# A change to a kernel

A Trainium2 kernel in raw Bass. Each change is traced through the code before it is run; then its result is given, and at the end why.

## The inputs

From the reference program:

~~~python
D_MODEL = 2048
BATCH = 1
SEQ = 256
DEPTH = 1
DIFF_HEADS = 8
DIFF_D = 64
NSA_HEADS = 8
NSA_KV = 2
NSA_GROUP = NSA_HEADS // NSA_KV
NSA_DK = 128
NSA_DV = 128
CMP_LEN = 32
CMP_STRIDE = 16
CMP_HIDDEN = 256
SLC_LEN = 64
SLC_TOPK = 16
WINDOW = 512
N_BUCKETS = 32
MAX_DISTANCE = 128
D_FF = 5632
CONV_W = 3
Q_BLOCK = 128
EPS = 1e-6
NEG = -1e30
FORCE = 1e30
TINY = 1e-30
DIFF_QK = DIFF_HEADS * 2 * DIFF_D
DIFF_V = DIFF_HEADS * 2 * DIFF_D
NSA_Q = NSA_HEADS * NSA_DK
NSA_K = NSA_KV * NSA_DK
NSA_V = NSA_KV * NSA_DV
N_GATES = NSA_HEADS * 3
SPLIT_SIZES = (DIFF_QK, DIFF_QK, DIFF_V, NSA_Q, NSA_K, NSA_V, NSA_K, NSA_V, NSA_K, NSA_V, N_GATES)
IN_COLS = 2 * DIFF_QK + DIFF_V + NSA_Q + 3 * (NSA_K + NSA_V) + N_GATES
MIX_WIDTH = DIFF_HEADS * 2 * DIFF_D + NSA_HEADS * NSA_DV
ATTN_WIDTH = D_MODEL // 2
HEAD_DIM = 64
N_Q_HEADS = ATTN_WIDTH // HEAD_DIM
N_KV_HEADS = 2
GROUP = N_Q_HEADS // N_KV_HEADS
KV_WIDTH = N_KV_HEADS * HEAD_DIM
WINDOW_2 = 128
BLOCK = 128
def setup_inputs(seed=0):
    out = dict(first_inputs(seed))
    for name, value in second_inputs(seed + 1).items():
        if name != "x":
            out[name + "_2"] = value
    return out
def setup_inputs(seed=0):
    import zlib
    import numpy as np
    out = dict(_drawn_inputs(seed))
    spreads = {}
    factors = {'lambda_q2': 8.0,
     'cmp_pos_k': 8.0,
     'conv_b': 5.884,
     'rnn_lb_logits_2': 8.0,
     'rnn_norm_gain_2': 3.908}
    for name, (base, spread) in spreads.items():
        noise = np.random.default_rng([zlib.crc32(name.encode()), seed]).standard_normal(out[name].shape)
        drawn = base * np.exp(spread * noise) if base else spread * noise
        out[name] = __import__('jax').numpy.asarray(drawn.astype(out[name].dtype))
    for name, factor in factors.items():
        out[name] = (out[name] * factor).astype(out[name].dtype)
    return out
~~~

## The kernel

This version passes the check below. Parts that the changes do not touch are left out, as marked.

~~~python
import math
import numpy as np
import concourse.bass as bass
from concourse import mybir
from contextlib import ExitStack
F32 = mybir.dt.float32
F32R = mybir.dt.float32r
I32 = mybir.dt.int32
ALU = mybir.AluOpType
ACT = mybir.ActivationFunctionType
AX = mybir.AxisListType
P = 128
D = 2048
S = 256
TT = S // P
KC = D // P
# ... lines 17 to 43 left out
NW = 512
TC = TILE // NW
# ... lines 46 to 51 left out
IN2_BLOCKS += [("tok", C_IR, NW), ("tok", C_IR + NW, NW), ("tok", C_GR, NW), ("tok", C_GR + NW, NW)]
# ... lines 53 to 63 left out
IN1_BLOCKS += [("feat", C_NQ + 256 * i, 256) for i in range(1, 4)] + [("tok", C_DV, NW)]
for _i in range(4):
    IN1_BLOCKS += [("feat", C_DQ + 256 * _i, 256), ("feat", C_DK + 256 * _i, 256)]
IN1_BLOCKS += [("tok", C_DV + NW, NW)]
# ... lines 68 to 83 left out
NORMED = {"out1": 0, "down1b": 1, "out2": 2, "down2b": 3}
HELD = 4
PIECES = 6
LAST = slice(3 * NW, 4 * NW)
LAST_BANK = {"out1": 6, "down1b": 6, "out2": 2, "down2b": 6}
TURN_BANK = {"n2": (2, 3, 4, 5, 6, 7, 2, 3), "n3": (2, 3, 4, 5, 6, 7, 2, 3), "n4": (4, 5, 6, 7, 2, 3, 4, 5)}
# ... lines 90 to 106 left out
def plan():
    out, n, acc, up = {}, 0, 0, 0
    order = [("in1", "mixed", 12, 8), ("out1", "tok", 4, 8),
             ("up1a", "feat", 12, FT), ("down1a", "tok", 4, 12), ("up1b", "feat", 10, FT), ("down1b", "tok", 4, 10),
             ("in2", "mixed", 11, 8), ("out2", "tok", 4, 8),
             ("up2a", "feat", 8, FT), ("down2a", "tok", 4, 16), ("up2b", "feat", 8, FT), ("down2b", "tok", 4, 16)]
    for name, kind, blocks, tiles in order:
        out[name] = Gemm(kind, n, blocks, tiles, up if kind == "feat" else acc, int(name in ("up1b", "down1b", "up2b", "down2b")))
# ... lines 115 to 164 left out
def build(nc, w, out, scratch, roots):
# ... lines 166 to 168 left out
    def ev(name):
        if name not in sems:
            sems[name] = ctx.enter_context(nc.semaphore(name))
        return sems[name]
    with ctx:
# ... lines 174 to 238 left out
        sig_g = sb("sig_g", [P, TT, NW], F32, mixer2)
# ... lines 240 to 256 left out
        def spans_of(e, first=0, heads=HR):
            n = (HR * S) >> e
            at = slice(n // HR * first, n // HR * (first + heads))
# ... lines 260 to 265 left out
        acts = {"n1": act1, "mix1": act1, "n2": actu, "n3": act2, "mix2": act2, "n4": actu}
# ... lines 267 to 269 left out
        both = ExitStack()
# ... lines 271 to 277 left out
        PS = ctx.enter_context(nc.psum_tensor("PS", [P, 8, 512], F32))
# ... lines 279 to 283 left out
        GAIN = {"n1": 0, "n2": 16, "n3": 32, "n4": 48, "attn": 64, "subln": 72, "rnn": 73, "one": 74}
        C_LB = 76
        def gain_of(turn, c):
            if turn == "mix1":
                at = GAIN["subln"] if c < HD else GAIN["one"]
            elif turn == "mix2":
                at = GAIN["attn"] + c if c < 8 else GAIN["rnn"]
            else:
                at = GAIN[turn] + c
            return cols[:, at:at + 1]
        def src_of(turn, t, c):
            if turn == "mix1":
                return DV[:, t, c * P:(c + 1) * P]
            if turn == "mix2":
                return wout[:, t, c * P:(c + 1) * P] if c < 8 else GR[:, t, (c - 8) * P:(c - 7) * P]
            return x[:, t, c * P:(c + 1) * P]
        WT = {"down1a": (w["w_down"][0], 0), "down1b": (w["w_down"][0], 24),
# ... lines 301 to 304 left out
        PAIRS = {"down1a": 2, "down1b": 0, "out2": 2, "down2a": 2, "down2b": 2}
        def width(name, b):
            return NW
        def used(n):
            return n + SPLITS
        def tok_order(eng, name, tile, take, before, defer, extra, ahead, beside=None):
# ... lines 311 to 341 left out
        def place(name, i, b):
            if i is None:
                return b * NW, b, b % 2, width(name, b)
            return i * (2 * NW) + b * NW, i * 2 + b, b, NW
        def span(start, size):
            return slice(start, start + size) if isinstance(start, int) else bass.ds(start, size)
# ... lines 348 to 372 left out
        def in1_tok_dst(k):
            return (VS[:, :, :], VWG[:, :, :], DV[:, :, 0:NW], DV[:, :, NW:2 * NW])[IN1_TOK[k]]
# ... lines 375 to 385 left out
        def tok_dst(k):
            return (KV[:, :, :], IR[:, :, 0:NW], IR[:, :, NW:2 * NW], GR[:, :, 0:NW], GR[:, :, NW:2 * NW])[TOK_NO[k]]
        block = ctx.enter_context(nc.Block())
        @block.sync
        def _(sp):
# ... lines 391 to 421 left out
            for n in range(REGION1_TILES):
# ... lines 423 to 427 left out
                else:
                    b, q = out1_tile(n)
                    chunks, wd, row = TC, NW, (TC * q + 8) % KC
                    src = w["w_out"][0][row * P:(row + TC) * P, b * NW:(b + 1) * NW].rearrange("(c p) n -> p c n", p=P)
# ... lines 432 to 439 left out
            tok("down1b")
# ... lines 441 to 452 left out
            for k in range(PIECES):
                sp.wait_ge(ev("resid"), 3 * PIECES + k + 1)
                t, at = (0, slice(1024 * k, 1024 * k + 1024)) if k < 2 else (1, slice(512 * (k - 2), 512 * (k - 1)))
                sp.dma_start(out[0, t * P:(t + 1) * P, at], x[:, t, at]).then_inc(ev("stored"), 16)
            sp.wait_ge(ev("stored"), 16 * PIECES)
        @block.gpsimd
        def _(pool):
# ... lines 460 to 539 left out
            pool.wait_ge(ev("resid"), 2 * PIECES)
# ... lines 541 to 563 left out
        def _(act):
            def first_tile(name, j):
                n = G[name].first
                act.wait_ge(ev("tile_used"), used(n + j - SPLITS + 1))
                act.wait_ge(ev(f"landed{j}"), 16 * (n // STAGES + 1))
                wd = in2_width(j) if name == "in2" else TILE
                nc.scalar.activation(whi[:, j % SPLITS, 0:wd], stage[:, j, 0:wd], ACT.Copy).then_inc(ev("hi_done"), 1)
            def last_squares(name, sums_of, t):
# ... lines 572 to 579 left out
                src = yacc[:, t, LAST] if sums_of else PS[:, LAST_BANK[name] + t, :]
                to = PS[:, t, :] if sums_of else yacc[:, t, LAST]
                nc.scalar.activation(to, src, ACT.Square, accum_out=parts[:, t, 3:4]).then_inc(ev("part"), 1)
            def passage(name, nxt, turn, nth):
                sums_of = name != "out1" and name != "out2"
                last_squares(name, sums_of, 0)
                for j in range(3):
                    first_tile(nxt, j)
                last_squares(name, sums_of, 1)
                squares_of_x(nth, (0,))
                first_tile(nxt, 3)
                split_turned(turn, range(0, 8), TURN_BANK[turn])
                if nxt == "in2":
                    first_tile(nxt, 4)
                split_turned(turn, range(8, KC), TURN_BANK[turn])
                squares_of_x(nth, (1,))
            def tok(name, dst, before=None, defer=False, beside=None):
                g = G[name]
                junk = PS[:, 4 * (1 - g.turned):4 * (1 - g.turned) + 4, :]
                def tile(i, b, j, n):
                    s = b * g.tiles + j
                    wd = TC * (width(name, b) if i is None else NW)
# ... lines 602 to 626 left out
            def squares_of_x(n, pieces):
                for k in pieces:
                    if n:
                        act.wait_ge(ev("resid"), PIECES * (n - 1) + (1, 2, 4, 6)[k])
                    t, at = k // 2, k % 2
                    half_ = slice(at * 1024, (at + 1) * 1024)
# ... lines 633 to 640 left out
            def split_turned(turn, chunks=range(KC), banks=range(8)):
                for c in chunks:
                    act.wait_ge(ev("turned_" + turn), c // 2 + 1)
                    nc.scalar.activation(acts[turn][:, c, 0:S], PS[:, banks[c // 2], (c % 2) * S:(c % 2 + 1) * S], ACT.Copy,
                                         scale=gain_of(turn, c)).then_inc(ev("acthi_" + turn), 1)
# ... lines 646 to 707 left out
            for h in range(2):
                at = slice(h * (D // 2), (h + 1) * (D // 2))
# ... lines 710 to 713 left out
            for j in range(AHEAD):
                split_turned("n1", range(4 * j, 4 * j + 4))
                act.wait_ge(ev(f"landed{j}"), 16)
                nc.scalar.activation(whi[:, j, :], stage[:, j, :], ACT.Copy).then_inc(ev("hi_done"), 1)
            split_turned("n1", range(12, KC))
# ... lines 719 to 794 left out
            def out1_squares(b, end):
# ... lines 796 to 798 left out
                for t in range(TT):
                    last = nc.scalar.activation(work[:, t * NW:(t + 1) * NW], PS[:, 2 * (b % 2) + 4 * (b // 2) + t, :], ACT.Square,
# ... lines 801 to 853 left out
            tok("down1b", "squares of sums", before=last_up)
            passage("down1b", "in2", "n3", 2)
# ... lines 856 to 869 left out
            def sigmoids(g):
# ... lines 871 to 873 left out
                hs = slice(4 * g, 4 * g + 4)
# ... lines 875 to 877 left out
            def gate_sigmoid(g):
# ... lines 879 to 883 left out
                nc.scalar.activation(sig_g[:, :, :], GR[:, :, g * NW:(g + 1) * NW], ACT.Sigmoid).then_inc(ev("sig_g"), 1)
# ... lines 885 to 901 left out
            def blocks_out():
                act.wait_ge(ev("level_out"), 5)
                for q in range(P // NARROW):
                    at = slice(q * NARROW, (q + 1) * NARROW)
# ... lines 906 to 930 left out
            for n in range(FIRST["in2"], IN2_TILES + AHEAD):
# ... lines 932 to 958 left out
                if n in (89, 90):
                    split_turned("mix2", range(6 * (n - 89), 6 * (n - 88)), MIX2_BANK)
# ... lines 961 to 966 left out
            def last_chunks(j):
                if j == 2:
                    split_turned("mix2", range(12, KC), MIX2_BANK)
# ... lines 970 to 978 left out
        def _(dve):
            def first_tile(name, j):
                dve.wait_ge(ev("hi_done"), G[name].first + j + 1)
                wd = in2_width(j) if name == "in2" else TILE
                nc.vector.tensor_tensor(wlo[:, j % SPLITS, 0:wd], stage[:, j, 0:wd], whi[:, j % SPLITS, 0:wd].bitcast(F32), ALU.subtract)\
                    .then_inc(ev("lo_done"), 1)
            def tok(name, add, before=None, extra=None, beside=None):
                g = G[name]
                def tile(i, b, j, n):
                    s = b * g.tiles + j
                    wd = TC * (width(name, b) if i is None else NW)
# ... lines 990 to 1013 left out
                        dve.wait_ge(ev("hi_done"), i * FT + (g.first + j + 1))
                        nc.vector.tensor_tensor(wlo[:, j % SPLITS, :], stage[:, j, :], whi[:, j % SPLITS, :].bitcast(F32),
                                                ALU.subtract).then_inc(ev("lo_done"), 1)
                        if beside is not None and isinstance(i, int) and i == 0:
                            beside(j - 4)
                def join(i, s):
                    dve.wait_ge(ev("low_out"), i + (g.acc + 1))
                    to = pre[:, :, 2:2 + S] if conv else lowsum
                    nc.vector.tensor_tensor(to, PS[:, 4 * (s ^ g.turned):4 * (s ^ g.turned) + 4, 0:S], lowsum, ALU.add).then_inc(ev("pre_done"), 1)
                    dve.wait_ge(ev("row_in"), 16 if conv else 48)
                    dve.wait_ge(ev("pre_done"), i + (g.acc + 3))
                    row = root_row[:, :].rearrange("p (o s) -> p o s", o=1).broadcast_to((P, 4, S))
                    nc.vector.tensor_tensor(to, to, row, ALU.mult).then_inc(ev("pre_scaled"), 1)
                def taps(i):
                    for tap, name_ in ((1, "tap_mid"), (0, "conv_done")):
                        if tap:
                            dve.wait_ge(ev("tap"), i * 4 + 4 * (g.acc + 1))
                        else:
                            dve.wait_ge(ev("tap_mid"), i + (g.acc + 1))
                        for a in range(4):
                            f = i * 2 + (2 * (g.acc if name == "up1b" else 0) + a % 2 + F1 // P * (a // 2))
                            last = nc.vector.scalar_tensor_tensor(post[:, a, :], pre[:, a, tap:tap + S],
                                                                  convT[:, tap, span(f, 1)], post[:, a, :],
                                                                  ALU.mult, ALU.add)
                        last.then_inc(ev(name_), 1)
                def product(i):
                    if conv:
                        dve.wait_ge(ev("gelu"), i + (g.acc + 1))
                        nc.vector.tensor_tensor(post[:, 0:2, :], lowsum[:, 0:2, :], post[:, 2:4, :], ALU.mult)\
                            .then_inc(ev("prod"), 1)
                    else:
                        dve.wait_ge(ev("pre_scaled"), i + (g.acc + 1))
                        nc.vector.scalar_tensor_tensor(post[:, :, :], lowsum, 0.0, lowsum, ALU.max, ALU.mult)\
                            .then_inc(ev("prod"), 1)
                def low_parts(i):
                    k = 2 if conv else 4
                    dve.wait_ge(ev("g_hi"), i + (g.acc + 1))
                    nc.vector.tensor_tensor(gT[:, span(i * k, k), S:2 * S], post[:, 0:k, :],
                                            gT[:, span(i * k, k), 0:S].bitcast(F32), ALU.subtract).then_inc(ev("g_lo"), 1)
                def one(i, s, prev):
                    tiles(i, () if prev is None and before is None else (0, 1, 2, 3))
                    if prev is None and before is not None:
                        before()
                    if prev is not None:
                        join(prev, 1 - s)
                    tiles(i, (4,))
                    if prev is not None and conv:
                        taps(prev)
                    tiles(i, (5,))
                    if prev is not None:
                        product(prev)
                    tiles(i, (6,))
                    if prev is not None:
                        low_parts(prev)
                    tiles(i, (7,))
                one(0, 0, None)
                one(1, 1, 0)
                with dve.Fori(1, g.blocks // 2) as r:
                    one(r * 2, 0, r * 2 - 1)
                    one(r * 2 + 1, 1, r * 2)
                def tail(part):
                    if part == 0:
                        join(g.blocks - 1, 1)
                    if part == 1 and conv:
                        taps(g.blocks - 1)
                    if part == 2:
                        product(g.blocks - 1)
                        low_parts(g.blocks - 1)
                return tail
            def mean_square(k, src, dst, count, ready, n):
                dve.wait_ge(ev(ready), n)
                nc.vector.tensor_scalar(dst, src, 1.0 / count, EPS, ALU.mult, ALU.add).then_inc(ev("var"), 1)
            def root_of_x(k, n):
                dve.wait_ge(ev("ssq"), k)
                me(nc.vector.tensor_reduce(small[:, 0:2], parts[:, :, 4:6], AX.X, ALU.add))
                nc.vector.tensor_scalar(small[:, 2:4], small[:, 0:2], 1.0 / D, EPS, ALU.mult, ALU.add).then_inc(ev("var"), 1)
            def root_beside(name, k, n):
                def beside_tiles(j):
                    if j == 1:
                        root_of_x(k, n)
# ... lines 1094 to 1100 stand in the diff
            def first_parts(name):
                dve.wait_ge(ev("part"), 5 * NORMED[name] + 3)
                me(nc.vector.tensor_reduce(small[:, 22:24], parts[:, :, 0:3], AX.X, ALU.add))
                me(nc.vector.tensor_scalar(small[:, 22:24], small[:, 22:24], 1.0 / D, EPS, ALU.mult, ALU.add))
            def last_part(name, add, t, nxt=None):
                g, n = G[name], NORMED[name]
                psum = PS[:, LAST_BANK[name] + t, :]
                if add:
                    if t == 0:
                        dve.wait_ge(ev("half_tile"), n + 1)
# ... lines 1111 to 1117 stand in the diff
                                               ALU.mult, ALU.add).then_inc(ev("var"), 1)
                weighed = nc.vector.tensor_tensor(yacc[:, t, LAST], yacc[:, t, LAST] if add else psum, grow[:, LAST], ALU.mult)
                if add:
                    me(weighed)
                else:
# ... lines 1123 to 1129 stand in the diff
                                               ALU.mult, ALU.add).then_inc(ev("resid"), 1)
# ... lines 1131 to 1147 stand in the diff
                    first_tile(nxt, 4)
                else:
                    first_tile(nxt, 2)
                    split_turned(turn, range(8, 12), TURN_BANK[turn])
                    first_tile(nxt, 3)
                split_turned(turn, range(12, KC), TURN_BANK[turn])
            def me(ins):
                then(dve, "dve", ins)
            def nothing():
                pass
            dve.sem_inc(ev("lo_done"), STAGES)
            dve.sem_inc(ev("acc_free"), 2)
            dve.sem_inc(ev("pre_done"), 2)
            dve.sem_inc(ev("g_lo"), 1)
            dve.wait_ge(ev("first_vec_mm"), 1)
            nc.vector.tensor_copy(cols[:, 0:16], PS[:, 7, 0:16]).then_inc(ev("gains"), 1)
            nc.vector.memset(urow[:, S:SK], NEG).then_inc(ev("urow"), 1)
            dve.wait_ge(ev("gains"), 1)
            for j in range(AHEAD):
                split_turned("n1", range(4 * j, 4 * j + 4))
                dve.wait_ge(ev("hi_done"), j + 1)
                nc.vector.tensor_tensor(wlo[:, j, :], stage[:, j, :], whi[:, j, :].bitcast(F32), ALU.subtract).then_inc(ev("lo_done"), 1)
            split_turned("n1", range(12, KC))
            def bias_row():
                dve.wait_ge(ev("urow_mm"), 1)
                nc.vector.tensor_copy(urow[:, 0:S], PS[0:16, 5, 0:S]).then_inc(ev("urow"), 1)
            def other_vectors():
                dve.wait_ge(ev("more_vecs_mm"), 1)
                me(nc.vector.tensor_copy(cols[:, 16:74], PS[:, 7, 16:74]))
                me(nc.vector.tensor_scalar(cols[:, 72:73], cols[:, 72:73], 1.0 - LAM_INIT, None, ALU.mult))
                nc.vector.memset(cols[:, 74:75], 1.0)
                me(nc.vector.tensor_copy(cols[:, C_LB:C_LB + 16], PS[:, 7, 74:90]))
                nc.vector.tensor_copy(convT[:, :, :], PS[:, 6, :].rearrange("p (j f) -> p j f", j=4)[:, :, 0:88])
                nc.vector.tensor_copy(posT[:, :, :], PS[:, 7, 128:192].rearrange("p (v l) -> p v l", v=2)).then_inc(ev("cols"), 1)
            def lambdas():
                dve.wait_ge(ev("lam_in"), 64)
                dve.wait_ge(ev("cols"), 1)
                me(nc.vector.tensor_tensor(lamv[:, 0:2, :], lamv[:, 0:2, :], lamv[:, 2:4, :], ALU.mult))
                me(nc.vector.tensor_tensor(lbs[:, 32:40], cols[:, C_LB:C_LB + 8], cols[:, C_LB + 8:C_LB + 16], ALU.max))
                nc.vector.tensor_tensor(lbs[:, 0:8], cols[:, C_LB:C_LB + 8], lbs[:, 32:40], ALU.subtract)
                nc.vector.tensor_tensor(lbs[:, 8:16], cols[:, C_LB + 8:C_LB + 16], lbs[:, 32:40], ALU.subtract)
                nc.vector.tensor_reduce(small[:, 8:10], lamv[:, 0:2, :], AX.X, ALU.add).then_inc(ev("lam_dot"), 1)
            def lambdas_done():
                dve.wait_ge(ev("early_exp"), 1)
                me(nc.vector.tensor_tensor(small[:, 12:13], small[:, 11:12], small[:, 10:11], ALU.subtract))
                me(nc.vector.tensor_scalar(small[:, 12:13], small[:, 12:13], LAM_INIT, None, ALU.subtract))
                me(nc.vector.tensor_tensor(lbs[:, 32:40], lbs[:, 16:24], lbs[:, 24:32], ALU.add))
                me(nc.vector.reciprocal(lbs[:, 32:40], lbs[:, 32:40]))
                me(nc.vector.tensor_tensor(lbs[:, 32:40], lbs[:, 16:24], lbs[:, 32:40], ALU.mult))
                me(nc.vector.tensor_scalar(lbs[:, 40:48], lbs[:, 32:40], -1.0, 1.0, ALU.mult, ALU.add))
            def root_diagonal():
                dve.wait_ge(ev("rstd"), 1)
                dve.wait_ge(ev("ident_set"), 1)
                for t in range(TT):
                    nc.vector.tensor_scalar(rootd[:, t, :], ident[:, :], small[:, 4 + t:5 + t], None, ALU.mult).then_inc(ev("diag"), 1)
            def root_taken():
                dve.wait_ge(ev("row_mm"), 1)
                nc.vector.tensor_copy(root_row[:, :], PS[:, 4, 0:S]).then_inc(ev("row_set"), 1)
            def in1_times_row(k):
                to = in1_dst(k)
                dve.wait_ge(ev("row_set"), 1)
                dve.wait_ge(ev("in1_join"), IN1_FEAT[k] + 1)
                row = root_row[:, :].rearrange("p (o s) -> p o s", o=1).broadcast_to((P, 2, S))
                nc.vector.tensor_tensor(to, to, row, ALU.mult).then_inc(ev("in1_rooted"), 1)
            weights = small[:, 16:24].rearrange("p (s t) -> p s t", s=4)
            gate = gates[:, :, :].rearrange("p t (h b) -> p t h b", b=3)
            flat_c = cst[:, :, :, :].rearrange("p a t h -> p a (t h)")
            flat_p = pcs[:, :, :, :].rearrange("p t h c -> p (t h) c")[:, :, 0:NC]
            def in1_join(k):
                to = in1_dst(k)
                dve.wait_ge(ev("in1_low"), IN1_FEAT[k] + 1)
                nc.vector.scalar_tensor_tensor(to, PS[:, 2 * (k % 2):2 * (k % 2) + 2, 0:S], in1_root(k), to, ALU.mult, ALU.add)\
                    .then_inc(ev("in1_join"), 1)
            def with_bias(to, src, head):
                nc.vector.scalar_tensor_tensor(to[:, 0:P], src[:, 0:P], small[:, 4:5], bias[:, head, P:S], ALU.mult, ALU.add)
                return nc.vector.scalar_tensor_tensor(to[:, P:SK], src[:, P:SK], small[:, 5:6], bias[:, head, :], ALU.mult, ALU.add)
            def branch_front(r):
                dve.wait_ge(ev("branch_log_mm"), r + 1)
                if r == 0:
                    dve.wait_ge(ev("bias_in"), 16 * 8)
# ... lines 1228 to 1333 left out
            def out1_weighed(b):
                dve.wait_ge(ev("grow_in"), 16)
                dve.wait_ge(ev("part"), b + 1)
                for t in range(TT):
                    last = nc.vector.tensor_tensor(yacc[:, t, b * NW:(b + 1) * NW], PS[:, 2 * (b % 2) + 4 * (b // 2) + t, :],
                                                   grow[:, b * NW:(b + 1) * NW], ALU.mult)
# ... lines 1340 to 1405 left out
            dve.wait_ge(ev("acc_free"), 2 + G["down1b"].acc)
            tok("down1b", True, before=last_up)
            passage("down1b", True, "in2", "n3")
# ... lines 1409 to 1426 left out
            def forgets(g):
                hs = slice(4 * g, 4 * g + 4)
# ... lines 1429 to 1436 left out
            def keys(g):
                hs = slice(4 * g, 4 * g + 4)
# ... lines 1439 to 1506 left out
            def gate_silu(g):
                gr = GR[:, :, g * NW:(g + 1) * NW]
# ... lines 1509 to 1518 left out
            for n in range(FIRST["in2"], IN2_TILES + AHEAD):
# ... lines 1520 to 1531 left out
                if n - 8 in WINDOW_AT and WINDOW_AT[n - 8] % 2 == 0:
                    take_out2(WINDOW_AT[n - 8])
                    take_out2(WINDOW_AT[n - 8] + 1)
                if n - 4 in WINDOW_AT:
                    weigh2(WINDOW_AT[n - 4])
                if n - 3 in WINDOW_AT:
                    front2(WINDOW_AT[n - 3])
                if n == 55:
                    attention_root()
                if n in (53, 59):
                    forgets(n // 59)
                if n in (55, 60):
                    keys(n // 60)
                if n in (56, 62):
                    span_products(n // 62)
                if n == 57:
                    attention_scaled()
                if n - 3 in LEVEL_AT:
                    e = LEVEL_AT[n - 3]
                    if e == 0:
                        own_taken()
                    if e < 7:
                        level_grown(e)
                    if e < 5:
                        level_taken(e)
                if n in (VALUES_AT + 4, VALUES_AT + 5):
                    g = n - VALUES_AT - 4
                    mean_square(0, hstat[:, 0, 8 * g:8 * g + 8], hstat[:, 1, 8 * g:8 * g + 8], P, "o_out", g + 1)
                if n == 84:
                    gate_silu(0)
                if n == 85:
                    gated(0)
                if n in (89, 90):
                    split_turned("mix2", range(6 * (n - 89), 6 * (n - 88)), MIX2_BANK)
                ended = in2_end(n - 3)
                if ended in FEAT_NO:
                    join2(ended)
            gate_silu(1)
            def last_chunks(j):
                if j == 2:
                    split_turned("mix2", range(12, KC), MIX2_BANK)
            gated(1)
            tok("out2", False, beside=last_chunks)
            passage("out2", False, "up2a", "n4")
            last_up = feat("up2a", False, beside=root_beside("out2", 5, 12))
            tok("down2a", False, before=last_up)
            last_up = feat("up2b", False, before=nothing)
            dve.wait_ge(ev("acc_free"), 2 + G["down2b"].acc)
            tok("down2b", True, before=last_up)
            first_parts("down2b")
            for t in range(TT):
                last_part("down2b", True, t)
                for at in (slice(0, 1024), slice(1024, 2048)) if t == 0 else [slice(512 * q, 512 * q + 512) for q in range(4)]:
                    residual("down2b", t, at)
        @block.tensor
        def _(pe):
            def chunk(o, lhs, k, s, c, t, ends):
                h, l = whi[:, s, c * NW:(c + 1) * NW], wlo[:, s, c * NW:(c + 1) * NW]
                ah, al = lhs[:, k, t * P:(t + 1) * P], lhs[:, k, S + t * P:S + (t + 1) * P]
                nc.tensor.matmul(o, ah, h, start=k == 0, stop=False)
                nc.tensor.matmul(o, ah, l, start=False, stop=False)
                return nc.tensor.matmul(o, al, h, start=False, stop=ends and c == TC - 1)
            def held_tiles(name, lhs, base):
                T = G[name].tiles
                for t in range(TT):
                    for j in range(T - HELD, T):
                        if t == 0:
                            pe.wait_ge(ev("lo_done"), base + (j + 1 + STAGES))
                        for c in range(TC):
                            last = chunk(PS[:, LAST_BANK[name] + t, :], lhs, TC * j + c, (base + j) % SPLITS, c, t, j == T - 1)
                        if t == 1:
                            last.then_inc(ev("tile_used"), 1)
                    if t == 0:
                        last.then_inc(ev("half_tile"), 1)
            def turn_chunks(turn, cs, t=0):
                for c in cs:
                    o = PS[:, TURN_BANK[turn][c // 2], c % 2 * S:c % 2 * S + S]
                    at = slice(c * P, (c + 1) * P)
                    last = nc.tensor.transpose(o[:, t * P:(t + 1) * P], x[:, t, at], ident[:, :])
                    if t == 1 and c % 2:
# ... lines 1612 to 1619 stand in the diff
                pe.wait_ge(ev("resid"), PIECES * n + 3)
                turn_chunks(turn, range(0, 4), t=1)
# ... lines 1622 to 1633 stand in the diff
                g, pairs = G[name], PAIRS[name]
                T = g.tiles
                def one(i, b, base):
                    _, nb, bank, wd = place(name, i, b)
                    pe.wait_ge(ev("acc_free"), nb + (g.acc + 1))
                    ends = name in NORMED and i is None and b == g.blocks - 1
                    for j in range(T - HELD if ends else T):
                        if between is not None and b == 0:
                            between(j)
                        if turned is not None and b == 0:
                            pe.wait_ge(ev("actlo_" + turned), max(4, TC * (j + 1)))
                        if up is not None and b == 0 and j == T - (2 if up.startswith("up2") else 1):
                            pe.wait_ge(ev("g_lo"), 1 + G[up].acc + G[up].blocks)
                        s = (b * T + j) % SPLITS
                        pe.wait_ge(ev("lo_done"), base + (j + 1 + STAGES))
                        for c in range(TC):
                            for t in range(TT):
                                last = chunk(PS[:, 4 * g.turned + 2 * bank + t, 0:wd], lhs, TC * j + c, s, c, t, j == T - 1)
                        last.then_inc(ev("tile_used"), 1)
                    if ends:
                        held_tiles(name, lhs, base)
                if up is not None:
                    pe.wait_ge(ev("pre_done"), 1 + G[up].acc + G[up].blocks)
                    pe.wait_ge(ev("g_lo"), G[up].acc + G[up].blocks)
                if between is not None:
                    pairs = 0
                elif name in NORMED and pairs:
                    pairs -= 1
                if pairs:
                    with pe.Fori(0, pairs) as i:
                        for b in range(2):
                            one(i, b, i * (2 * T) + (g.first + b * T))
                for b in range(2 * pairs, g.blocks):
                    if extra is not None:
                        extra(b)
                    one(None, b, g.first + b * T)
            def feat(name, down=None, turned=None):
                g = G[name]
                def one(i, s):
                    new = turned is not None and isinstance(i, int) and i == 0
                    pe.wait_ge(ev("pre_done"), i + (g.acc + 1))
                    if s == 1 and down is not None:
                        pe.wait_ge(ev("acc_free"), 2 + G[down].acc + G[down].blocks)
                    for j in range(FT):
                        if new and j == 1:
                            last_chunks(turned)
                        pe.wait_ge(ev("hi_done"), i * FT + (g.first + j + 1))
                        for c in range(FC):
                            k = j % (FT // 2) * FC + c
                            if new and j < FT // 2:
                                pe.wait_ge(ev("actlo_" + turned), k + 1)
                            for f in range(2):
                                o = PS[:, 4 * (s ^ g.turned) + 2 * (j // (FT // 2)) + f, :]
                                at = slice(c * FW + f * P, c * FW + (f + 1) * P)
                                nc.tensor.matmul(o, whi[:, j % SPLITS, at], actu[:, k, :], start=k == 0, stop=False)
                        pe.wait_ge(ev("lo_done"), i * FT + (g.first + j + 1 + STAGES))
                        for c in range(FC):
                            k = j % (FT // 2) * FC + c
                            for f in range(2):
                                o = PS[:, 4 * (s ^ g.turned) + 2 * (j // (FT // 2)) + f, :]
                                at = slice(c * FW + f * P, c * FW + (f + 1) * P)
                                last = nc.tensor.matmul(o[:, S:2 * S], wlo[:, j % SPLITS, at], actu[:, k, 0:S],
                                                        start=False, stop=k == KC - 1)
                        last.then_inc(ev("tile_used"), 1)
                if turned is not None:
                    one(0, 0)
                    one(1, 1)
                with pe.Fori(1 if turned is not None else 0, g.blocks // 2) as r:
                    for s in range(2):
                        one(r * 2 + s, s)
            def first_turn(h):
                pe.wait_ge(ev(f"x_in{h}"), 16)
                for c in range(h * (KC // 2), (h + 1) * (KC // 2)):
                    for t in range(TT):
                        at = (c % 2) * S + t * P
                        last = nc.tensor.transpose(PS[:, c // 2, at:at + P], x[:, t, c * P:(c + 1) * P], ident[:, :])
                    if c % 2:
                        last.then_inc(ev("turned_n1"), 1)
            def keep_busy(times):
                for _ in range(times):
# ... lines 1714 to 1743 left out
            def in1_tile(n):
# ... lines 1745 to 1755 left out
                if kind == "feat":
                    for c in range(FC):
# ... lines 1758 to 1760 left out
                        for f in range(2):
                            o, at = PS[:, bank + f, :], slice(c * FW + f * P, c * FW + (f + 1) * P)
                            nc.tensor.matmul(o, whi[:, s, at], act1[:, at_k, :], start=at_k == 0, stop=False)
                    pe.wait_ge(ev("lo_done"), n + 1 + STAGES)
                    for c in range(FC):
                        at_k = FC * j + c
                        for f in range(2):
                            o, at = PS[:, bank + f, :], slice(c * FW + f * P, c * FW + (f + 1) * P)
# ... lines 1769 to 1783 left out
            def out1_here(n):
# ... lines 1785 to 1798 left out
                tok_tile(2 * (b % 2) + 4 * (b // 2), n % SPLITS, NW, TC * q).then_inc(ev("tile_used"), 1)
# ... lines 1800 to 1849 left out
            def compressed_values(h):
# ... lines 1851 to 1853 left out
                rows = slice(32 * (h % 4), 32 * (h % 4) + NC)
# ... lines 1855 to 1884 left out
            def diff_scores(r):
# ... lines 1886 to 1891 left out
                for first, end, keys in ((0, P, P), (P, S, S)):
                    for m in range(2):
                        rows = slice(64 * m, 64 * m + 64)
# ... lines 1895 to 1981 left out
            tok("down1b", gT1, "up1b")
            passage("down1b", "n3")
            def in2_tile(n):
# ... lines 1985 to 1996 left out
                if k == 0 and j == 2:
                    last_chunks("n3")
# ... lines 1999 to 2003 left out
                if kind == "feat":
                    for c in range(FC):
                        at_k = FC * j + c
                        for f in range(2):
                            o, at = PS[:, banks[f], :], slice(c * FW + f * P, c * FW + (f + 1) * P)
                            nc.tensor.matmul(o, whi[:, s, at], act2[:, at_k, :], start=at_k == 0, stop=False)
                    pe.wait_ge(ev("lo_done"), G["in2"].first + n + 1 + STAGES)
                    for c in range(FC):
                        at_k = FC * j + c
                        for f in range(2):
                            o, at = PS[:, banks[f], :], slice(c * FW + f * P, c * FW + (f + 1) * P)
# ... lines 2015 to 2038 left out
            def window_pair(p):
# ... lines 2040 to 2044 left out
                for first, last, keys in ((0, P, P), (P, S, S)):
                    for u in range(2):
                        rows = slice(64 * u, 64 * u + 64)
# ... lines 2048 to 2069 left out
            def level(e):
# ... lines 2071 to 2079 left out
                if e == 0:
                    for r in range(HR * TT):
                        for q in range(P // NARROW):
                            at = slice(r % TT * P + q * NARROW, r % TT * P + (q + 1) * NARROW)
# ... lines 2084 to 2096 left out
                elif e == 6:
                    for r in range(HR * TT):
                        h, at = r // TT, r % TT * P
                        rows = slice(r % TT * WIDE, (r % TT + 1) * WIDE)
# ... lines 2101 to 2108 left out
            def square(bank, keys, queries):
                for r in range(HR * TT):
                    for q in range(P // NARROW):
                        at = slice(r % TT * P + q * NARROW, r % TT * P + (q + 1) * NARROW)
# ... lines 2113 to 2115 left out
            def values(g):
# ... lines 2117 to 2120 left out
                for r in range(8 * g, 8 * g + 8):
                    h, t = r // TT, r % TT
                    v, o = slice(h * P, (h + 1) * P), PS[:, 6 - 2 * g + r % 8 // 4, r % 4 * P:(r % 4 + 1) * P]
# ... lines 2124 to 2192 left out
~~~

## The check

Each version is built for the chip and then run in the instruction-level simulator with its race detector on. The run must end, and the outputs must be finite and agree with the reference within bounds. A version can fail by a data race, a semaphore race, a deadlock, NaN or inf, wrong values, a read of memory that it has not written, or a refusal by the build. The simulator fills memory that was never written with NaN and refuses most reads of bytes that still belong to an earlier tile.

## Change 1, to the kernel above

~~~diff
--- before.py
+++ after.py
@@ -1094,7 +1094,7 @@
                 return beside_tiles
             def split_turned(turn, chunks=range(KC), banks=range(8)):
                 for c in chunks:
-                    dve.wait_ge(ev("acthi_" + turn), c // 2 * 2 + 2)
+                    dve.wait_ge(ev("acthi_" + turn), 1 if c == 0 else c // 2 * 2 + 2)
                     nc.vector.scalar_tensor_tensor(acts[turn][:, c, S:2 * S], PS[:, banks[c // 2], (c % 2) * S:(c % 2 + 1) * S],
                                                    gain_of(turn, c), acts[turn][:, c, 0:S].bitcast(F32),
                                                    ALU.mult, ALU.subtract).then_inc(ev("actlo_" + turn), 1)
@@ -1111,7 +1111,7 @@
                     else:
                         dve.wait_ge(ev("tile_used"), used(g.first + g.blocks * g.tiles))
                     nc.vector.tensor_tensor(yacc[:, t, LAST], psum, yacc[:, t, LAST], ALU.add).then_inc(ev("acc_free"), 1)
-                    if nxt is not None:
+                    if nxt is not None and t == 1:
                         first_tile(nxt, 1)
                 dve.wait_ge(ev("part"), 5 * n + 4 + t)
                 nc.vector.scalar_tensor_tensor(small[:, 2 + t:3 + t], parts[:, t, 3:4], 1.0 / D, small[:, 22 + t:23 + t],
@@ -1123,7 +1123,7 @@
                     weighed.then_inc(ev("acc_free"), 1)
                     dve.wait_ge(ev("acc_free"), g.acc + 6 + t)
                 if add and nxt is not None:
-                    first_tile(nxt, 2)
+                    first_tile(nxt, 2 * t)
                 dve.wait_ge(ev("rstd"), {0: 4, 1: 7, 2: 13, 3: 16}[n] + t)
             def residual(name, t, at):
                 nc.vector.scalar_tensor_tensor(x[:, t, at], yacc[:, t, at], small[:, 4 + t:5 + t], x[:, t, at],
@@ -1131,17 +1131,24 @@
             def passage(name, add, nxt, turn):
                 dve.wait_ge(ev("grow_in"), 16 * (NORMED[name] + 1))
                 first_parts(name)
-                last_part(name, add, 0)
+                last_part(name, add, 0, nxt)
                 residual(name, 0, slice(0, 1024))
-                first_tile(nxt, 0)
                 if not add:
+                    first_tile(nxt, 0)
                     first_tile(nxt, 1)
                 residual(name, 0, slice(1024, D))
                 last_part(name, add, 1, nxt)
-                for q in range(3):
-                    residual(name, 1, slice(q * NW, (q + 1) * NW))
-                split_turned(turn, range(0, 8), TURN_BANK[turn])
-                residual(name, 1, LAST)
+                residual(name, 1, slice(0, NW))
+                residual(name, 1, slice(NW, 2 * NW))
+                if add:
+                    residual(name, 1, slice(2 * NW, 3 * NW))
+                    split_turned(turn, range(0, 8), TURN_BANK[turn])
+                    residual(name, 1, LAST)
+                else:
+                    split_turned(turn, range(0, 4), TURN_BANK[turn])
+                    residual(name, 1, slice(2 * NW, 3 * NW))
+                    residual(name, 1, LAST)
+                    split_turned(turn, range(4, 8), TURN_BANK[turn])
                 if nxt == "in2":
                     first_tile(nxt, 3)
                     split_turned(turn, range(8, 12), TURN_BANK[turn])
@@ -1612,8 +1619,10 @@
                         last.then_inc(ev("turned_" + turn), 1)
             def passage(name, turn):
                 n = NORMED[name]
+                pe.wait_ge(ev("resid"), PIECES * n + 1)
+                turn_chunks(turn, range(0, 8))
                 pe.wait_ge(ev("resid"), PIECES * n + 2)
-                turn_chunks(turn, range(0, 10))
+                turn_chunks(turn, range(8, 10))
                 if name == "down1b":
                     for _ in range(2):
                         turn_chunks(turn, range(0, 10))
@@ -1622,12 +1631,16 @@
                 turn_chunks(turn, range(10, 12))
                 pe.wait_ge(ev("resid"), PIECES * n + 4)
                 turn_chunks(turn, range(4, 8), t=1)
-                pe.wait_ge(ev("resid"), PIECES * n + 5)
-                turn_chunks(turn, range(8, 12), t=1)
+                if name == "down1b":
+                    pe.wait_ge(ev("resid"), PIECES * n + 5)
+                    turn_chunks(turn, range(8, 12), t=1)
             def last_chunks(turn):
                 n = {"n2": 0, "n3": 1, "n4": 2}[turn]
                 pe.wait_ge(ev("actlo_" + turn), 4)
                 turn_chunks(turn, range(12, KC))
+                if turn != "n3":
+                    pe.wait_ge(ev("resid"), PIECES * n + 5)
+                    turn_chunks(turn, range(8, 12), t=1)
                 pe.wait_ge(ev("resid"), PIECES * n + 6)
                 turn_chunks(turn, range(12, KC), t=1)
             def tok(name, lhs, up=None, turned=None, extra=None, between=None):
~~~

### Trace

1. The diff, hunk by hunk.
- Hunk 1: the DVE `split_turned` wait on `acthi_<turn>` for `c == 0` drops from 2 to 1. It touches `PS[:, banks[0], 0:S]`, `acts[turn][:, 0, :]` and the turns n1 to n4 and mix2.
- Hunk 2: `first_tile(nxt, 1)` in `last_part` now runs only for `t == 1` (`wlo` slot 1, `hi_done`, `lo_done`).
- Hunk 3: `first_tile(nxt, 2)` becomes `first_tile(nxt, 2 * t)`, so tile 0 at t=0 and tile 2 at t=1.
- Hunk 4: the DVE `passage` passes `nxt` at t=0, keeps `first_tile(nxt, 0)` for `not add` only, and reorders `residual` and `split_turned` (`x`, `yacc`, `resid`, `actlo_<turn>`).
- Hunk 5: the PE `passage` transposes chunks 0 to 7 at t=0 after `resid` reaches `PIECES * n + 1`, and chunks 8 and 9 after `+ 2` (banks of `TURN_BANK`).
- Hunk 6: the t=1 transposes of chunks 8 to 11 stay in `passage` for `down1b` and move into `last_chunks` for n2 and n4 (`resid`, `turned_<turn>`).

2. Hunk 1, the two sides. ACT's `split_turned` runs, per chunk, `act.wait_ge(ev("turned_" + turn), c // 2 + 1)`, then an activation that reads `PS[:, banks[c // 2], (c % 2) * S:(c % 2 + 1) * S]` and ends in `.then_inc(ev("acthi_" + turn), 1)`. Chunks 0 and 1 both have `c // 2 == 0`, so both read `banks[0]`: columns 0:256 and 256:512, on all 128 partitions. With `PS` shaped `[P, 8, 512]` in F32, one index of the middle dimension is one 2 KiB bank.

3. The counts for turn n1, `banks=range(8)`. PE `first_turn(0)` raises `turned_n1` to 1 after chunk 1. ACT chunk 0 waits for 1, reads bank 0 columns 0:256, and raises `acthi_n1` to 1. ACT chunk 1 also waits only for `turned_n1 >= 1`, already met, reads bank 0 columns 256:512, and raises `acthi_n1` to 2. The old DVE waits were 2, 2, 4, 4 for c = 0 to 3, 8 for c = 7 and 16 for c = 15: each pair waited until ACT had finished both halves of the bank. The new waits are 1, 2, 4, 4, and unchanged from there.

4. Are the data dependences of DVE chunk 0 still met? It reads `acts[turn][:, 0, 0:S]`, written by ACT chunk 0, whose completion gives the count 1. Its PSUM columns were written by the transposes that ACT chunk 0 waited for. It writes `acts[turn][:, 0, S:2 * S]`, which ACT chunk 1 does not touch. The byte-level dependences hold.

5. Is the bank free of a second engine? DVE chunk 0 reads bank 0 columns 0:256 once `acthi_n1` is 1. ACT chunk 1 reads bank 0 columns 256:512 with no wait on `actlo_n1` or any other DVE semaphore in the printed loop. On the DVE side, the instructions before the n1 loop are four `sem_inc`s, the wait on `first_vec_mm`, the `cols` copy, the `urow` memset and `dve.wait_ge(ev("gains"), 1)`; none of them involves `acthi_n1` reaching 2. DVE's read becomes ready at the completion of ACT chunk 0, and the wait of ACT chunk 1 is already met by then. The Trainium skill, page "PSUM — Partial Sum Buffer", states that two engines on one bank and quadrant at once raise a collision error, a ScalarE read against a VectorE read included, even at disjoint columns, and that PSUM must be guarded by bank and quadrant rather than by address. The old value 2 was that guard. The pair is now unordered: a bank conflict on bank 0 in the first turn. It repeats on bank 2 for n2 and n3 and on bank 4 for n4.

6. Hunks 2 and 3, tile order on DVE. For `down1b` (`add` true): t=0 gives `first_tile(nxt, 0)`, t=1 gives tiles 1 then 2, and the rest of `passage` gives 3 and 4. `lo_done` still rises in order 0 to 4. For `add` false, both conditions sit under `add`, and `passage` gives 0 and 1, then 2 and 3. Each tile is split exactly once. `down2b` calls `last_part` with `nxt=None` and is unaffected.

7. Can tile 0 in its earlier place block? It now sits before `dve.wait_ge(ev("rstd"), ...)` at t=0 and waits for `hi_done >= first + 1`. ACT issues `first_tile(nxt, 0)` right after `last_squares(name, sums_of, 0)` and waits on `tile_used` and `landed0`. `tile_used` comes from PE `held_tiles` at t=1, which waits on `lo_done` values from the earlier `tok`. The `var` increment for t=0 is issued before this tile. The producer of `rstd` is in lines left out. The printed lines show no cycle here.

8. Hunk 4, `resid` numbering. The order is still t=0 0:1024, t=0 1024:2048, then t=1 pieces 0, 1, 2 and `LAST`: values +1 to +6. For `not add`, `split_turned(range(0, 4))` needs `acthi >= 4`, hence `turned >= 2`, which PE gives after `resid + 3`, already issued. `split_turned(range(4, 8))` needs `turned >= 4`, given after `resid + 4`. Both waits can be met.

9. Hunk 5. Chunks 0 to 7 read `x[:, 0, 0:1024]`, which piece +1 writes. They write banks 2 to 5 for n2 and n3, away from `LAST_BANK` 6 and 7, and banks 4 to 7 for n4, away from `LAST_BANK["out2"]` 2 and 3. For `down1b`, `last_squares` uses banks 0 and 1 as junk. For `down1b`, earlier readers of banks 4 and 5 include the `tok` evacuations, whose lines are left out; `first_parts` and the in-order DVE work precede piece +1. Chunks 8 and 9 for n2 land in bank 6 after `+ 2`, the same wait as before. For `out1`, DVE's `weighed` read of bank 6 at t=0 precedes piece +1.

10. Hunk 6. For n2, PE `last_chunks` runs at `j == 1` of `feat`. Tile j=0 needs `actlo` for its first `FC` chunks, `hi_done` and `lo_done` of tile 0; `FC` is left out. In `last_chunks`, `actlo >= 4` comes from the DVE split of chunks 0 to 3, and `resid + 5` and `+ 6` follow it directly. `turned` still rises 5, 6 (chunks 9, 11), then 7, 8 (chunks 13, 15). ACT waits for `turned >= 5` at chunk 8, after `first_tile(nxt, 3)`; `hi_done` for tile 1 was produced earlier. If tile 0 needs at most eight chunks, DVE supplies them without chunks 8 to 11, so the chain completes. The t=1 writes into banks 6 and 7 (n2) keep their `resid + 5` wait, which follows the `weighed` read of bank 7.

11. Weighing. Steps 6 to 10 show no certain fault in the printed lines. Step 5 shows an unordered ScalarE read and VectorE read of one PSUM bank, present on every schedule as a missing order and met first in turn n1, at the very start of the kernel. The forecast is a failure by PSUM bank conflict between DVE chunk 0 and ACT chunk 1 of `split_turned`; the remaining doubt is only whether the detector reports a read against a read.

Verdict before the run: it fails with a data race (chance of passing: 14 in 100).

### Result

The version failed with a data race.

~~~text
PsumBankConflict: PSUM bank conflict (core 0): DVE READ(PS) and the earlier Activation READ(PS) both use PSUM bank 0, partitions 0-31, and nothing orders them: the earlier instruction is Activation instruction #5 and engine DVE is only synchronized with Activation instructions through #4.
Prior Instruction I-1911 : ACT Activation wait:S[turned_n1]>=1 out=[dt.float32r@act1_set+512:[[8192, 128], [1, 256]]] in=[dt.float32@PS_set+256:[[4096, 128], [1, 256]], 0, dt.float32@cols_set+1:[[96, 128], [1, 1]], 0] func=ActivationFunctionType.Copy  update:S[acthi_n1]++1
Current Instruction I-5201 : DVE TensorScalarPtr wait:S[acthi_n1]>=1 out=[dt.float32r@act1_set+256:[[8192, 128], [1, 256]]] in=[dt.float32@PS_set:[[4096, 128], [1, 256]], dt.float32@cols_set:[[96, 128], [1, 1]], dt.float32@act1_set:[[8192, 128], [1, 256]]] op0=AluOpType.mult reverse0=False op1=AluOpType.subtract reverse1=False apply_transpose=False is_tensor_scalar_addr=False is_scalar_tensor_tensor=True is_tensor_tensor_scan=False negate_second_output=False  update:S[actlo_n1]++1
~~~

## Trying a fix

Step 5 found this fault. The message's Prior Instruction, the Activation with `wait:S[turned_n1]>=1` and `update:S[acthi_n1]++1`, is ACT chunk 1; the DVE TensorScalarPtr with `wait:S[acthi_n1]>=1` is chunk 0, both on PSUM bank 0. The wait must count both chunks again, so the line of hunk 1 returns to 2.

~~~diff
--- before.py
+++ after.py
@@ -1095,5 +1095,5 @@
             def split_turned(turn, chunks=range(KC), banks=range(8)):
                 for c in chunks:
-                    dve.wait_ge(ev("acthi_" + turn), 1 if c == 0 else c // 2 * 2 + 2)
+                    dve.wait_ge(ev("acthi_" + turn), c // 2 * 2 + 2)
                     nc.vector.scalar_tensor_tensor(acts[turn][:, c, S:2 * S], PS[:, banks[c // 2], (c % 2) * S:(c % 2 + 1) * S],
                                                    gain_of(turn, c), acts[turn][:, c, 0:S].bitcast(F32),
~~~

With the count of 2, DVE chunk 0 starts only after ACT has read both halves of the bank, in every turn. The remaining hunks keep the order of `lo_done` and `resid`. The risk is a second fault that the first hid: the earlier transposes of chunks 0 to 7 into banks whose other readers stand in left-out lines, or a circular wait around `last_chunks`. Steps 7 to 10 find neither in the printed lines, so a pass is likelier. Chance of passing: 77 in 100.

The patched version passed the check.

The pass confirms that the one wait was the fault and that the remaining hunks together clear the check; no hunk was tested alone, and the patched version was not run on a chip. The patch cures the fault by ordering VectorE's chunk 0 after both ScalarE reads of the bank. It gives up that part of the change: the overlap of VectorE's chunk 0 with ScalarE's chunk 1.

## Why change 1 failed

The deciding rule comes from the Trainium skill, "PSUM — Partial Sum Buffer": two engines must not use one bank and quadrant at once, read against read and disjoint columns included. Before the change, `c // 2 * 2 + 2` kept VectorE out of the bank until ScalarE had finished both halves.

A chip can be harmed: that page reports error 1004 and wrong data for colliding readers when the accesses overlap (not run on a chip).

The trace in hindsight. The trace's forecast was right, by the real cause, and step 5 decided it.

The message settles the doubt of step 11: the detector reports a read against a read. The repeats on bank 2 for n2 and n3 and bank 4 for n4 match `TURN_BANK`, but no message showed them.

Step 7 rested on the left-out producer of `rstd`, step 9 on left-out `tok` evacuations, and step 10 on the unprinted `FC`. The patched version differs from the failing one only in the one wait, so those reorderings, taken together, clear the check.

To carry over. When a cross-engine wait before a PSUM access is lowered to the count that the data dependence alone needs, check whether the other engine still has an access to come in the same bank and quadrant that nothing else orders against it. Reads of disjoint columns can collide too, so a wait rounded up to a whole pair of chunks may be the bank guard.
